# A change to a kernel

A Trainium2 kernel in raw Bass. Each change is traced through the code before it is run; then its result is given, and at the end why.

## The inputs

From the reference program:

~~~python
D_MODEL = 1024
BATCH = 1
SEQ = 512
DEPTH = 2
HEAD_DIM = 64
A_HEADS = 8
A_KV_HEADS = 2
B_GROUPS = ((128, 1), (512, 4), (2048, 16))
B_HEADS_PER_GROUP = 4
B_HEADS = len(B_GROUPS) * B_HEADS_PER_GROUP
GRID_W = 64
ROPE_THETA = 10000.0
Q_BLOCK = 128
N_EXPERTS = 16
N_GROUPS = 4
EXPERTS_PER_GROUP = N_EXPERTS // N_GROUPS
TOP_K = 2
D_EXPERT = 256
LN_EPS = 1e-5
RMS_EPS = 1e-6
DN_ALPHA = (2.0 * DEPTH) ** 0.25
DN_BETA = (8.0 * DEPTH) ** -0.25
A_Q = A_HEADS * HEAD_DIM
A_KV = A_KV_HEADS * HEAD_DIM
B_W = B_HEADS * HEAD_DIM
B_OUT = B_HEADS_PER_GROUP * HEAD_DIM
N_IN = A_Q + 2 * A_KV + 3 * B_W + 2 * D_MODEL
IN_SPLITS = (A_Q, A_Q + A_KV, A_Q + 2 * A_KV, A_Q + 2 * A_KV + B_W,
             A_Q + 2 * A_KV + 2 * B_W, A_Q + 2 * A_KV + 3 * B_W)
EPS = 1e-6
D_FF = 4 * D_MODEL
N_EVEN = (DEPTH + 1) // 2
N_ODD = DEPTH // 2
CHUNK = 128
BLOCK_Q = 128
REL_BUCKETS = 32
REL_MAX_DIST = 128
N_BIAS_HEADS = 8
SSD_D_INNER = D_MODEL
SSD_HEAD_DIM = 64
SSD_GROUPS = 4
def setup_inputs(seed=0):
    out = dict(first_inputs(seed))
    for name, value in second_inputs(seed + 1).items():
        if name != "x":
            out[name + "_2"] = value
    return out
def setup_inputs(seed=0):
    import zlib
    import numpy as np
    out = dict(_drawn_inputs(seed))
    spreads = {}
    factors = {'b_ada': 3.191,
     'q_norm_g': 8.0,
     'k_norm_g': 21.918,
     'router_bias': 2.669,
     'e_conv_b_2': 5.899,
     'e_D_2': 16.072,
     'o_sinks_2': 8.0}
    for name, (base, spread) in spreads.items():
        noise = np.random.default_rng([zlib.crc32(name.encode()), seed]).standard_normal(out[name].shape)
        drawn = base * np.exp(spread * noise) if base else spread * noise
        out[name] = jnp.asarray(drawn.astype(out[name].dtype))
    for name, factor in factors.items():
        out[name] = (out[name] * factor).astype(out[name].dtype)
    return out
~~~

## The kernel

This version passes the check below. Parts that the changes do not touch are left out, as marked.

~~~python
import itertools
import math
from contextlib import ExitStack, contextmanager
import numpy as np
import concourse.bass as bass
from concourse import mybir
F32 = mybir.dt.float32
F32R = mybir.dt.float32r
ALU = mybir.AluOpType
ACT = mybir.ActivationFunctionType
AX = mybir.AxisListType.X
P = 128
S = 512
NT = S // P
D = 1024
KD = D // P
DEPTH = 2
HD = 64
A_HEADS, A_KV = 8, 2
B_HEADS = 12
BG = 4
REACH = 64
CLS = 4
N_EXP, EPG, D_EXP = 16, 4, 256
SIDE = 128
BLOCKS = (2 * S + N_EXP * (P - 1)) // P
# ... lines 27 to 29 left out
LN_EPS, RMS_EPS = 1e-5, 1e-6
HALF = 2048
C_GATE, C_QKD, C_VD = 3072, 768, 2304
SSD_HEADS, SSD_GROUPS, SSD_STATE = 16, 4, 128
RET_HEADS, RET_V = 4, 256
BIAS_W = 640
BIAS_AT = 147456
# ... lines 37 to 39 left out
def fresh(name):
    return f"{name}_{next(_serial)}"
def on_chip(nc, name, shape, dtype=F32, side=None, line=LINE):
    return nc.sbuf_tensor(name, shape, dtype, side=side, align_bytes=line if 4 * math.prod(shape[1:]) >= 512 else 32)
# ... lines 44 to 51 left out
def stage(nc, names):
    nc.reset_free_semaphores(sorted(nc.free_semaphores))
    with ExitStack() as c:
        sems = [c.enter_context(nc.semaphore(fresh(n))) for n in names.split()]
        with nc.Block() as block:
            yield (block, *sems)
        nums = sorted(s.num for s in sems)
        assert nums == list(range(nums[0], nums[-1] + 1))
        nc.multi_engine_barrier(nc.engines, sems_to_clear=range(nums[0], nums[-1] + 1))
def bcast(ap, axis, n):
    u = ap.unsqueeze(axis)
    return u.to_broadcast([n if i == axis else d for i, d in enumerate(u.shape)])
def chain(pe, out, lhs, rhs, ks, first=True, last=True):
    for i, k in enumerate(ks):
        mm = pe.matmul(out, lhs(k), rhs(k), start=first and i == 0, stop=last and i == len(ks) - 1)
    return mm
def chain3(pe, out, lhs, rhs, ks, first=True, last=True):
# ... lines 69 to 74 left out
def warm_up(k, pe, bank, n=12):
    for _ in range(n):
        pe.matmul(k.ps[:, bank, 0:P], k.ident[:], k.ident[:], start=True, stop=True)
class Weights:
    NAMES = "half0_landed half1_landed high_done low_done half_read"
    def __init__(self, k, sems):
        self.k = k
        self.landed, (self.high, self.low, self.read) = sems[0:2], sems[2:5]
# ... lines 83 to 117 left out
def pair_of(nc, c, name, shape, side=None):
    return tuple(c.enter_context(on_chip(nc, fresh(name + e), shape, F32R, side=side, line=2 * LINE)) for e in ("_hi", "_lo"))
def constants():
# ... lines 121 to 124 left out
    row, col = (tok // 64).astype(f), (tok % 64).astype(f)
# ... lines 126 to 130 left out
    band = np.zeros((P, 3, 2, 2, 256), f)
# ... lines 132 to 138 left out
    cls = np.zeros((P, 2, BG, P), f)
# ... lines 140 to 155 left out
    hot = np.zeros((33, BIAS_W), f)
# ... lines 157 to 174 left out
class Core:
    def __init__(self, nc, c, A, K):
        self.nc, self.A, self.K = nc, A, K
        sb = lambda n, s: c.enter_context(on_chip(nc, fresh(n), s, F32))
        self.mod = sb("mod", [P, 48])
        self.cond = sb("cond", [P, 2, KD])
        self.parts = tuple(c.enter_context(on_chip(nc, n, [P, 2, HALF], F32R, line=4 * LINE)) for n in ("w_hi", "w_lo"))
        self.x = sb("x_res", [P, NT, D])
        self.ring = sb("ring", [P, 2, HALF])
        self.ident = sb("ident_sb", [P, P])
        self.ps = c.enter_context(nc.psum_tensor("ps", [P, 8, 512], F32))
        self.sums = nc.dram_tensor("mod_sums", [2, P, 32 * P], F32, kind="Internal").ap()
        self.sums_2 = nc.dram_tensor("mod_sums_2", [2 * DEPTH, P, 24 * P], F32, kind="Internal").ap()
        self.row_moves = [c.enter_context(nc.semaphore(n)) for n in ("rows_scattered", "rows_got0", "rows_got1", "rows_got2", "rows_got3")]
        self.ahead = [c.enter_context(nc.semaphore(n)) for n in ("ahead0_landed", "ahead1_landed")]
        self.ahead_n = 48 * DEPTH
        self.first_units = c.enter_context(nc.semaphore("first_units"))
        self.bias_moved = c.enter_context(nc.semaphore("bias_moved"))
        self.x_moved = c.enter_context(nc.semaphore("x_moved"))
        self.slots_x = nc.dram_tensor("slots_x", [BLOCKS * P, D], F32, kind="Internal").ap()
        self.slots_y = nc.dram_tensor("slots_y", [BLOCKS * P, D], F32, kind="Internal").ap()
        self.scratch = nc.dram_tensor("scratch", [4 * S * D], F32, kind="Internal").ap()
# ... lines 197 to 199 left out
    def load_ahead(self, sp, pairs):
        for i, (dst, src) in enumerate(pairs):
            sp.dma_start(dst, src).then_inc(self.ahead[i], 16)
    def first_halves(self, w, c0, n=512, kt=KD, feature=False):
        raw = lambda i, a, b: self.ring[:, i, 0:a * b].rearrange("p (k n) -> p k n", k=a)
        if feature:
            return [(raw(i, KD, 256), w[:, :, c0 + 256 * i:c0 + 256 * (i + 1)]) for i in range(2)]
        return [(raw(i, kt // 2, n), w[:, kt // 2 * i:kt // 2 * (i + 1), c0:c0 + n]) for i in range(2)]
def split_products(pe, W, u, i, outs, weight, other, ks, weight_left, first=True, last=True):
# ... lines 209 to 217 left out
def feature_unit(k, pe, W, hT, u, b, before=None):
# ... lines 219 to 221 left out
        wv = [W.part(a, i, KD, 256) for a in range(2)]
        split_products(pe, W, u, i, [k.ps[:, 4 * b + 2 * i + m, :] for m in range(2)], lambda a, m, q: wv[a][:, q, m * P:(m + 1) * P],
                       lambda a, m, q: hT[a][:, q, :], range(KD), True).then_inc(W.read, 1)
def token_unit(k, pe, W, hT, u, b, n, kt=KD, before=None):
    for i in range(2):
        if before is not None:
            before(i)
        wv = [W.part(a, i, kt // 2, n) for a in range(2)]
# ... lines 230 to 274 stand in the diff
        @block.tensor
        def _(pe):
            pe.wait_ge(bias_in, 32)
            pe.wait_ge(neg_done, 1)
# ... lines 279 to 305 stand in the diff
    def __init__(self, k, c, sems, which, width):
        self.k, self.which, self.width = k, which, width
        self.landed, (self.sum, self.step) = sems[0:2], sems[2:4]
        self.slots = c.enter_context(on_chip(k.nc, fresh("cols_slots"), [P, 2, KD, width], F32))
        self.acc = c.enter_context(on_chip(k.nc, fresh("cols_acc"), [P, self.COUNT * width], F32))
    def start(self, dve):
        dve.nop().then_inc(self.sum, 2)
    def load(self, sp, s, i, src):
        sp.wait_ge(self.sum, s + 1)
        sp.dma_start(self.slots[:, i], src).then_inc(self.landed[i], 16)
    def work(self, dve, s, i, round_, at):
        V, slot, acc, cond = self.k.nc.vector, self.slots[:, i], self.acc[:, bass.ds(at, self.width)], self.k.cond[:, self.which, :]
        dve.wait_ge(self.landed[i], 16 * round_ + 16)
        V.tensor_scalar(acc, slot[:, 0, :], cond[:, 0:1], None, ALU.mult).then_inc(self.step, 1)
# ... lines 320 to 323 left out
class Handover:
    NAMES = ("row_landed rows_made row_out tile_done y_out half_sq y_sum y_root x_added x_sq x_root in_made turned high_out low_out "
             "gate_out hand_step")
    def __init__(self, k, c, sems, y, out, xn, junk, sums=None, gains=None, rows=None, whole=False, late_rows=None):
        sb = lambda name, s: c.enter_context(on_chip(k.nc, fresh(name), s, F32))
        self.k, self.y, self.out, self.xn, self.junk, self.sums, self.gains, self.whole = k, y, out, xn, junk, sums, gains, whole
# ... lines 330 to 333 left out
            self.raw, self.scale, self.shift = rows or (sb("braw", [6, 512]), sb("scale_row", [P, D]), sb("shift_row", [P, D]))
            self.ones = sb("ones_m", [P, P])
        (self.row_landed, self.rows_made, self.row_out, self.tile_done, self.y_out, self.half_sq, self.y_sum, self.y_root, self.x_added,
         self.x_sq, self.x_root, self.in_made, self.turned, self.high_out, self.low_out, self.gate_out, self.step) = sems
        self.started = 1 if out is None else 2
    def pair(self, t):
        ps = self.k.ps
# ... lines 341 to 345 left out
    def load(self, sp, sums, b, gains):
        if sums is not None:
            sp.dma_start(self.sums, sums).then_inc(self.row_landed, 16)
# ... lines 349 to 351 left out
    def start(self, dve):
        self.k.nc.vector.memset(self.eps[:], RMS_EPS).then_inc(self.step, 1)
        if self.out is not None:
            self.k.nc.vector.memset(self.ones[:], 1.0).then_inc(self.step, 1)
    def row(self, pe, r, bank):
# ... lines 357 to 364 left out
        for r, bank in zip((4, 5), self.gate_banks()):
            mm = self.row(pe, r, bank)
        mm.then_inc(self.rows_made, 1)
    def shift_out(self, act, b0):
        act.wait_ge(self.rows_made, 1)
        self.k.nc.scalar.copy(self.shift[:].rearrange("p (b n) -> p b n", b=2), self.k.ps[:, b0:b0 + 2, :]).then_inc(self.row_out, 1)
    def scale_out(self, dve, b0):
        dve.wait_ge(self.rows_made, 1)
        halves = lambda ap: ap.rearrange("p (b n) -> p b n", b=2)
        self.k.nc.vector.scalar_tensor_tensor(halves(self.scale[:]), self.k.ps[:, b0 + 2:b0 + 4, :], 1.0, halves(self.gains[:, 0, :]),
                                              ALU.add, ALU.mult).then_inc(self.row_out, 1)
# ... lines 376 to 410 left out
    def high(self, act, t):
        act.wait_ge(self.turned, t + 1)
        self.k.nc.scalar.copy(self.four(self.out[0][:, :, t * P:(t + 1) * P]), self.pair(t).rearrange("p b (q n) -> p b q n", n=P)).then_inc(self.high_out, 1)
# ... lines 414 to 423 left out
        V, y, x = self.k.nc.vector, self.y[:, t, :], self.k.x[:, t, :]
# ... lines 425 to 428 left out
    def modulate(self, dve, t, link):
        V, xn = self.k.nc.vector, self.xn[:, t % 2, :]
# ... lines 431 to 451 left out
def by_tile(k, pe, W, u, hand, src, kt):
    half = kt // 2
# ... lines 454 to 518 left out
    link = Link(dve, hand.step)
    link.n = hand.started
# ... lines 521 to 560 left out
class Heads:
    NAMES = "start_done gated sq_made ms_made rooted y_made turned high_out low_out head_step"
    def __init__(self, k, c, sems, src, out, nh, before=None, after=None, column=None, row=None, squares=None):
        sb = lambda name, s: c.enter_context(on_chip(k.nc, fresh(name), s, F32))
        self.k, self.src, self.out, self.nh, self.before, self.after, self.column, self.row = k, src, out, nh, before, after, column, row
        self.sq = sb("head_squares", [P, 2, D]) if squares is None else squares
# ... lines 567 to 569 left out
        self.link = None
# ... lines 571 to 574 left out
    def start(self, dve):
        self.link = Link(dve, self.step)
        self.k.nc.vector.memset(self.eps[:], RMS_EPS).then_inc(self.start_done, 1)
# ... lines 578 to 597 left out
        V, y, m = self.k.nc.vector, self.src[:, t, :], self.ms[:, t, :]
# ... lines 599 to 603 left out
        ins = V.tensor_tensor(self.per_head(y), self.per_head(y), bcast(m, 2, D // self.nh), ALU.mult)
# ... lines 605 to 617 left out
    def high(self, act, t):
        act.wait_ge(self.turned, t + 1)
        dst = self.out[0][:, :, t * P:(t + 1) * P]
        if self.column is None:
            ins = self.k.nc.scalar.copy(dst, self.turned_view(t))
        else:
            ins = self.k.nc.scalar.activation(dst, self.turned_view(t), ACT.Copy, scale=self.column)
        ins.then_inc(self.high_out, 1)
    def low(self, dve, t):
        dve.wait_ge(self.high_out, t + 1)
        V, cols = self.k.nc.vector, slice(t * P, (t + 1) * P)
# ... lines 629 to 633 left out
def norm_projection(k, w, y, first, heads, ahead, next_ahead, hand_of=None):
    nc = k.nc
    half = KD // 2
    with ExitStack() as c:
# ... lines 638 to 641 left out
        H = Heads(k, c, sems[5:15], out=out, **heads)
        y_done, row_in = sems[15:17]
        hand, mod = hand_of(c, sems[17:]) if hand_of is not None else (None, None)
        row = None
        if hand is not None:
            y_done = hand.y_out
            row = c.enter_context(on_chip(nc, fresh("norm_row"), [P, D], F32))
# ... lines 649 to 755 left out
        def _(sp):
            W.came_ahead(sp, ahead)
            sp.wait_ge(W.low, 4)
            k.load_ahead(sp, next_ahead)
        @block.scalar
        def _(act):
            W.split_high(act, 0, 0, 16)
            for q in range(4):
                act.wait_ge(t_done, q + 1)
                nc.scalar.copy(soT[0][:, q, :], k.ps[:, q, :]).then_inc(s_high, 1)
            W.split_high(act, 0, 1, 16)
            hand.shift_out(act, 4)
            hand_over_on_scalar(k, act, hand, ahead + 16)
# ... lines 769 to 809 left out
class SidePieces:
    NAMES = "piece0_landed piece1_landed piece2_landed piece3_landed sum0_stored sum1_stored piece_used piece_step"
    WIDTH, ROWS = 512, 2
    EACH = KD // ROWS
    def __init__(self, k, c, sems, which, src, dst, slots=4):
        self.n = slots
        self.k, self.which, self.src, self.dst = k, which, src, dst
        self.landed, self.stored, (self.used, self.step) = sems[0:4], sems[4:6], sems[6:8]
        self.slots = c.enter_context(on_chip(k.nc, fresh("pieces"), [P, self.n, self.ROWS, self.WIDTH], F32))
        self.acc = c.enter_context(on_chip(k.nc, fresh("piece_sums"), [P, 2, self.WIDTH], F32))
# ... lines 820 to 829 left out
        V, (s, r) = self.k.nc.vector, divmod(j, self.EACH)
        slot, acc, cond = self.slots[:, j % self.n], self.acc[:, s % 2, :], self.k.cond[:, self.which(s), :]
# ... lines 832 to 851 left out
    NAMES = "b_landed sums_landed ones_done b_done sum_done mod_done"
    def __init__(self, k, c, sems, sums, b, n, out, plus_one, gains, acc=None, banks=(6, 7)):
        sb = lambda n_, s: c.enter_context(on_chip(k.nc, fresh(n_), s, F32))
        self.k, self.sums, self.b, self.n, self.out, self.plus_one, self.gains = k, sums, b, n, out, plus_one, gains
        self.b_landed, self.landed, self.ones_done, self.b_done, self.sum_done, self.mod_done = sems
        self.acc = sb("sums", [P, n, P]) if acc is None else acc
        self.raw, self.ones, self.bcol = sb("braw", [n + 16, P]), sb("ones_m", [P, 1]), sb("bcol", [P, n + 16])
        self.banks = banks
        self.nr = n + (16 if gains is not None else 0)
    def start_load(self, sp):
        n = self.n
        if self.sums is not None:
            sp.dma_start(self.acc[:], self.sums).then_inc(self.landed, 16)
        sp.dma_start(self.raw[0:n, :], self.b.rearrange("(j p) -> j p", p=P)).then_inc(self.b_landed, 16)
        if self.gains is not None:
            sp.dma_start(self.raw[n:n + 16, :], self.gains.rearrange("g (k p) -> (g k) p", p=P)).then_inc(self.b_landed, 16)
# ... lines 868 to 880 left out
    def start(self, dve):
        self.k.nc.vector.memset(self.ones[:], 1.0).then_inc(self.ones_done, 1)
    def finish(self, dve, link):
        V, k, n, nr, bcol, out = self.k.nc.vector, self.k, self.n, self.nr, self.bcol, self.out
# ... lines 885 to 894 left out
    NAMES = "router_landed w_split"
    def __init__(self, k, c):
        sb = lambda n, s, t=F32: c.enter_context(on_chip(k.nc, fresh(n), s, t))
        self.k = k
        self.wr, self.wp = sb("wr", [P, KD, N_EXP]), pair_of(k.nc, c, "wr", [P, KD, N_EXP])
        self.rb, self.before = sb("rb", [P, N_EXP]), sb("before_sb", [P, 4, 4])
        self.steps, self.first_of, self.tri = sb("steps", [P, STEPS]), sb("first_of", [P, N_EXP, N_EXP]), sb("tri_sb", [P, P])
    def signals(self, sems):
        self.landed, self.w_split = sems
# ... lines 904 to 912 left out
        V = self.k.nc.vector
# ... lines 914 to 921 left out
def norm_to_hT(k, out, rms, eps, scale, shift, affine=None, store=None, src=None, mod=None, router=None, ahead=None, reload=None):
# ... lines 923 to 927 left out
        sb = lambda n, s: c.enter_context(on_chip(nc, fresh(n), s, F32))
        xn = k.ring[:].rearrange("p b n -> p (b n)").rearrange("p (t d) -> p t d", t=NT)
        ex, st, mv = sb("less_high", [P, 4, S]), sb("stats", [P, NT, 2, 6]), sb("mv", [P, NT, 2])
        tmp, rstd, nb = (sb(n, [P, rounds, NT]) for n in ("var", "rstd", "neg_mean"))
# ... lines 932 to 937 left out
        tail = ModulationTail(k, c, sems[0:6], *mod) if mod is not None else None
# ... lines 939 to 979 left out
            def invert(r, t):
                dve.wait_ge(root_done, r * NT + t + 1)
                f = rstd[:, r, t:t + 1]
                if rms:
                    V.reciprocal(f, f).then_inc(factors, 1)
                else:
                    link(V.reciprocal(f, f))
                    V.scalar_tensor_tensor(nb[:, r, t:t + 1], mv[:, t, 0:1], -1.0, f, ALU.mult, ALU.mult).then_inc(factors, 1)
# ... lines 988 to 1035 left out
            def normalise(r, t):
                act.wait_ge(factors, r * NT + t + 1)
                dst = xn[:, t, :] if r == rounds - 1 and store is None else src[:, t, :]
                if rms:
                    ins = nc.scalar.activation(dst, src[:, t, :], ACT.Copy, scale=rstd[:, r, t:t + 1])
                else:
                    ins = nc.scalar.activation(dst, src[:, t, :], ACT.Identity, scale=rstd[:, r, t:t + 1], bias=nb[:, r, t:t + 1])
                ins.then_inc(normed, 1)
# ... lines 1044 to 1075 left out
                def transposes(t, qs):
                    pe.wait_ge(normed, (rounds - 1) * NT + t + 1)
                    for q in qs:
                        mm = pe.transpose(k.ps[:, q, t * P:(t + 1) * P], xn[:, t, q * P:(q + 1) * P], k.ident[:])
                        if t == NT - 1:
                            mm.then_inc(t_done, 1)
# ... lines 1082 to 1113 left out
        sb = lambda n, s: c.enter_context(on_chip(nc, fresh(n), s, F32))
        v0c = T["v0c"]
# ... lines 1116 to 1124 left out
        side = SidePieces(k, c, sems[5:], lambda s: 0, w_side, side_out, slots=3)
# ... lines 1126 to 1268 left out
                V.tensor_copy(T["qaT"][:, q, :], k.ps[:, q, :]).then_inc(q_out, 1)
            W.done(dve, U - 1, 1)
            for j in (2, 3):
                last = V.tensor_copy(T["vc"][:, j, :, 0:HD], k.ps[:, 4 + j, :].rearrange("p (h d) -> p h d", d=HD))
            link(last)
            dve.wait_ge(t_done, 6)
            link(V.tensor_copy(T["kaT"][:, 1, :], k.ps[:, 1, :]))
def order_v0(k, v0c, v0):
    n = BG * (HD + 1)
    back = k.scratch[0:S * n]
    rows = back.rearrange("(t n) -> t n", n=n)
    v0 = v0[:].rearrange("p c h d -> p c (h d)")
    return [[(back.rearrange("(i f) -> i f", i=P), v0c[:].rearrange("p r h d -> p (r h d)"))],
            [(v0[:, 1:4, :], rows[64:448].rearrange("(c p) n -> p c n", p=P)), (v0[64:P, 0, :], rows[0:64]), (v0[0:64, 4, :], rows[448:512])]]
# ... lines 1283 to 1295 left out
def attention(k, groups, loads=(), space=None, late=(), ahead=None, warm=12, round_at=None):
# ... lines 1297 to 1409 left out
        def _(pool):
            for i in range(N):
                if of_class[i]:
                    pool.wait_ge(max_done, i + 1)
                    x = per_head(sc[:, i % 3], i)
                    nc.gpsimd.tensor_tensor(x, x, bcast(nm(i), 2, width(i)), ALU.add).then_inc(less_done, 1)
# ... lines 1416 to 1766 left out
            def normalise(r, t):
                at = norms.index((r, t)) + 1
                act.wait_ge(var_done, at)
                nc.scalar.activation(rstd[:, r, t:t + 1], var[:, r, t:t + 1], ACT.Sqrt).then_inc(root_done, 1)
                act.wait_ge(factors, at)
                if r and t >= 2:
                    act.wait_ge(turned, t - 1)
                dst = xn[:, t % 2, :] if r else k.x[:, t, :]
                nc.scalar.activation(dst, k.x[:, t, :], ACT.Identity, scale=rstd[:, r, t:t + 1], bias=nb[:, r, t:t + 1]).then_inc(normed, 1)
# ... lines 1776 to 1819 left out
            def invert(r, t):
                dve.wait_ge(root_done, norms.index((r, t)) + 1)
                f = rstd[:, r, t:t + 1]
                link(V.reciprocal(f, f))
                V.scalar_tensor_tensor(nb[:, r, t:t + 1], mv[:, t, 0:1], -1.0, f, ALU.mult, ALU.mult).then_inc(factors, 1)
# ... lines 1825 to 1896 left out
RAW, PARTS, DIRECT = 4, 6, 2
# ... lines 1898 to 1910 left out
def moe(k, l, hT, wg, wu, wd, grow, router, early):
# ... lines 1912 to 1914 left out
    with ExitStack() as c:
# ... lines 1916 to 1926 left out
        nb, start, shift = sb("nb_r", [P, N_EXP]), sb("start_r", [P, N_EXP]), sb("shift_r", [P, N_EXP])
# ... lines 1928 to 1938 left out
        xn = k.ring[:].rearrange("p b n -> p (b n)").rearrange("p (t d) -> p t d", t=NT)
# ... lines 1940 to 1955 left out
        raw_landed, x_landed, y_stored = (raw0, raw1, raw2, raw3), (x0_landed, x1_landed), (y0_stored, y1_stored)
# ... lines 1957 to 2165 left out
        def _(dve):
# ... lines 2167 to 2235 left out
            def split_x(b):
                dve.wait_ge(xh_done, b + 1)
                hi, lo = xT[b % 2]
                V.tensor_tensor(features(lo), k.ps[:, x_bank(b):x_bank(b) + 2, :], features(hi).bitcast(F32), ALU.subtract).then_inc(xs_done, 1)
# ... lines 2240 to 2251 left out
            for b in range(NB + 1):
# ... lines 2253 to 2259 left out
                if v >= 0:
                    dve.wait_ge(ah_done, v + 1)
                    hi, lo = (aT[v % 2][a][:].rearrange("p f n -> p (f n)") for a in range(2))
                    V.tensor_tensor(lo, k.ps[:, 4, 256 * (v % 2):256 * (v % 2 + 1)], hi.bitcast(F32), ALU.subtract).then_inc(al_done, 1)
# ... lines 2264 to 2269 left out
                    dve.wait_ge(sg_done, b + 1)
                    if b >= 2:
                        dve.wait_ge(at_done, b - 1)
                    V.tensor_tensor(act_t[:, b % 2, :], k.ps[:, b % 2, D_EXP:2 * D_EXP], sg[:, b % 2, :], ALU.mult).then_inc(act_done, 1)
            scaled_rows(NB - 1)
            dve.wait_ge(x_scaled, NT)
            for t in range(NT):
                dve.wait_ge(got[t], 32 * l + 32)
# ... lines 2278 to 2329 stand in the diff
    groups = []
    for pair in range(A_HEADS // 2):
        for t in range(NT):
            for h in (2 * pair, 2 * pair + 1):
                p0, g = 64 * (h % 2), h // 4
                head = (T["qaT"][p0:p0 + 64, pair, t * P:(t + 1) * P], T["kaT"][p0:p0 + 64, g, :],
                        [T["kva"][:, j, 128 + 64 * g:192 + 64 * g] for j in range(NT)])
                groups.append(dict(kind="global", heads=[head], out=T["oa"][:, t, h * HD:(h + 1) * HD]))
    return groups
def dilated_groups(T, band, cls):
    groups = []
    for t in range(NT):
        for odd in range(2):
            rows, heads = slice(64 * odd, 64 * odd + 64), []
            for g in range(2):
                for half in range(2):
                    q, kk = (T[n][rows, 2 * g + half, t * P:(t + 1) * P] for n in ("qcT", "kcT"))
                    heads.append((q, kk, [T["vc"][:, t, BG * g + 2 * half + odd, :]]))
            u = T["U12"][:, 2 * t + odd].rearrange("p g h d -> p (g h) d")
            groups.append(dict(kind="dilated", heads=heads, bias=cls[:, odd], out=u[:, :, 0:HD + 1], nm=u[:, :, HD + 1]))
        for odd in range(2):
            rows, heads = slice(64 * odd, 64 * odd + 64), []
            for half in range(2):
                heads.append((T["q0T"][rows, half, t * P:(t + 1) * P], T["k0T"][rows, half, t * P:t * P + 256],
                              [T["v0"][:, t + j, 2 * half + odd, :] for j in range(2)]))
            u = T["U0"][:, 2 * t + odd]
            groups.append(dict(kind="dilated", heads=heads, bias=band[:, 0 if t == 0 else 2 if t == NT - 1 else 1, odd],
# ... lines 2357 to 2366 stand in the diff
    with ExitStack() as c:
        block, *sems, free_act, free_dve, moved = c.enter_context(
            stage(nc, Weights.NAMES + (f" {SidePieces.NAMES}" if side_of is not None else "") + " free_act free_dve moved"))
        W = Weights(k, sems[0:5])
        side = SidePieces(k, c, sems[5:], lambda s: 1, *side_of[1:], slots=slots) if side_of is not None else None
        ST = side_of[0] if side_of is not None else 0
        SJ = ST * SidePieces.EACH
        pieces = lambda u: range(SJ * u // N, SJ * (u + 1) // N)
        @block.sync
        def _(sp):
            def weights(u, i):
                c0, n, major, *_r = plan[u]
                if major == "feature":
# ... lines 2380 to 2386 left out
            for u in range(N):
# ... lines 2388 to 2394 left out
                if u == 1:
                    sp.wait_ge(k.bias_moved, 32)
                    for dst, src in loads:
                        sp.dma_start(dst, src).then_inc(moved, 16)
            if loads:
                sp.wait_ge(moved, 16 * len(loads))
# ... lines 2401 to 2403 left out
        def _(pe):
            W.start_read(pe)
            for u, (c0, n, major, *_r) in enumerate(plan):
# ... lines 2407 to 2411 left out
                elif major == "few":
                    for i in range(2):
                        wv = [W.part(a, i, KD // 2, n) for a in range(2)]
                        split_products(pe, W, u, i, [k.ps[0:n, 4 * (u % 2), :]], lambda a, m, q: wv[a][:, q - 4 * i, :],
                                       lambda a, m, q: hT[a][:, q, :], range(4 * i, 4 * i + 4), True, first=i == 0, last=i == 1).then_inc(W.read, 1)
# ... lines 2417 to 2460 left out
def conv_projection(k, w, hT, xbc, z, T, side_of, ahead):
# ... lines 2462 to 2466 left out
    with ExitStack() as c:
# ... lines 2468 to 2470 left out
        par, tri, ones, dt = T["par"], T["tri"], sb("ones", [P, P]), T["dt"]
        log_decay, nacs, eacs, dte, etot = (T[n] for n in ("log_decay", "nacs", "eacs", "dte", "etot"))
        e, zs, z2, acc, cs = (sb(n, [P, NT, H]) for n in ("e_sp", "z_sp", "z2_sp", "acc_sp", "cs_ss"))
# ... lines 2474 to 2705 left out
def mlp(k, w1, w2, hT, y, ahead, side_of=None, mod=None, next_ahead=None, store=None):
    nc = k.nc
    with ExitStack() as c:
        hid = pair_of(nc, c, "hid", [P, KD, S])
        ex = c.enter_context(on_chip(nc, fresh("hid_exact"), [P, 4, S], F32))
# ... lines 2711 to 2746 left out
        def _(act):
            act.nop().then_inc(W.high, 2)
            for u in range(1, 4 * C):
                W.split_high(act, u, 0, 16 * u + 16)
                if u == 4 * C - 2 and side is not None:
                    hand.shift_out(act, 0)
                W.split_high(act, u, 1, 16 * u + 16)
            hand_over_on_scalar(k, act, hand, ahead + 16)
        @block.gpsimd
        def _(pool):
            W.start_low(pool)
            with pool.Fori(0, C) as ch:
                for j in range(4):
                    for i in range(2):
                        W.split_low(pool, 4 * ch + j, i)
# ... lines 2762 to 2862 left out
        def _(sp):
            k.load_ahead(sp, next_ahead)
# ... lines 2865 to 2998 left out
        def _(sp):
            sp.dma_start(lr[:], bcast(lam, 0, P)).then_inc(in_landed, 16)
            sp.wait_ge(in_landed, 16)
            k.load_ahead(sp, next_ahead)
# ... lines 3003 to 3145 left out
        def _(sp):
            sp.dma_start(dec[:], k.K["ret_decay"]).then_inc(in_landed, 16)
            sp.wait_ge(in_landed, 16)
            k.load_ahead(sp, next_ahead)
        @block.scalar
        def _(act):
            round_ahead(k, act, ahead)
# ... lines 3153 to 3254 left out
            def transposes(x, bank, n):
                for q in range(n):
                    for t in range(NT):
                        mm = pe.transpose(k.ps[:, bank + q, t * P:(t + 1) * P], x(t, q), k.ident[:])
                    mm.then_inc(t_done, 1)
# ... lines 3260 to 3477 left out
~~~

## The check

Each version is built for the chip and then run in the instruction-level simulator with its race detector on. The run must end, and the outputs must be finite and agree with the reference within bounds. A version can fail by a data race, a semaphore race, a deadlock, NaN or inf, wrong values, a read of memory that it has not written, or a refusal by the build. The simulator fills memory that was never written with NaN and refuses most reads of bytes that still belong to an earlier tile.

## Change 1, to the kernel above

~~~diff
--- before.py
+++ after.py
@@ -230,45 +230,49 @@
         split_products(pe, W, u, i, [k.ps[:, 4 * b + t, 0:n] for t in range(NT)], lambda a, t, q: wv[a][:, q - kt // 2 * i, :],
                        lambda a, t, q: hT[a][:, q, t * P:(t + 1) * P], range(kt // 2 * i, kt // 2 * (i + 1)), False,
                        first=i == 0, last=i == 1).then_inc(W.read, 1)
-def start_up(k, x_source, w, b):
+def start_up(k, hT, x_source, w, b, ahead):
     nc, A = k.nc, k.A
     with ExitStack() as c:
-        craw = c.enter_context(on_chip(nc, fresh("craw"), [P, 2, KD], F32))
-        slots = c.enter_context(on_chip(nc, fresh("first_slots"), [P, 4, KD, 512], F32))
-        acc = c.enter_context(on_chip(nc, fresh("first_acc"), [P, 4, 512], F32))
+        sb = lambda n, s: c.enter_context(on_chip(nc, fresh(n), s, F32))
+        craw, slots, acc = sb("craw", [P, 2, KD]), sb("first_slots", [P, 4, KD, 512]), sb("first_acc", [P, 4, 512])
+        braw, bcol, ones = sb("braw", [16, P]), sb("bcol", [P, 16]), sb("ones_m", [P, 1])
+        ex, st, mv = sb("less_high", [P, KD, S]), sb("stats", [P, NT, 2, 6]), sb("mv", [P, NT, 2])
+        var, rstd, nb = (sb(n, [P, NT]) for n in ("var", "rstd", "neg_mean"))
         H = 8
-        hot, rel = c.enter_context(on_chip(nc, fresh("hot"), [33, BIAS_W], F32)), c.enter_context(on_chip(nc, fresh("rel"), [33, H], F32))
-        row = c.enter_context(on_chip(nc, fresh("bias_row"), [H, BIAS_W], F32))
+        hot, rel, row = sb("hot", [33, BIAS_W]), sb("rel", [33, H]), sb("bias_row", [H, BIAS_W])
+        xn = k.ring[:].rearrange("p b n -> p (b n)").rearrange("p (t d) -> p t d", t=NT)
         flat = k.scratch[BIAS_AT:BIAS_AT + H * P * BIAS_W]
         small = k.scratch[BIAS_AT + H * P * BIAS_W:BIAS_AT + H * (P + 1) * BIAS_W]
-        block, in_landed, ident_landed, w0, w1, w2, w3, cond_done, acc_done, bias_in, neg_done, row_done, row_out, step, *sems = c.enter_context(
-            stage(nc, f"in_landed ident_landed w0 w1 w2 w3 cond_done acc_done bias_in neg_done row_done row_out step {ModulationTail.NAMES}"))
-        tail = ModulationTail(k, c, sems, None, b, 16, k.mod, (8,), None, acc=acc[:].rearrange("p i (j n) -> p (i j) n", n=P))
-        landed = (w0, w1, w2, w3)
+        (block, in_landed, ident_landed, b_landed, x0, x1, x2, x3, wa0, wb0, wa1, wb1, wa2, wb2, wa3, wb3, bias_in, neg_done, cond_done, row_done, row_out,
+         ones_done, b_turned, b_done, var_done, root_done, factors, normed, t_done, acc_done, sum_done, mod_done, high_out, near, low_act, low_dve, step) = c.enter_context(
+            stage(nc, "in_landed ident_landed b_landed x0 x1 x2 x3 wa0 wb0 wa1 wb1 wa2 wb2 wa3 wb3 bias_in neg_done cond_done row_done row_out "
+                      "ones_done b_turned b_done var_done root_done factors normed t_done acc_done sum_done mod_done high_out near low_act low_dve step"))
+        x_landed, w_landed = (x0, x1, x2, x3), ((wa0, wb0), (wa1, wb1), (wa2, wb2), (wa3, wb3))
+        blocks = (0, 2, 1, 3)
+        order = (0, 1, 2, 3, 4, 5, 7, 6)
+        act_adds = (0, 1, 2, 5)
+        shift, scale = k.mod[:, 0:KD], k.mod[:, KD:2 * KD]
         @block.sync
         def _(sp):
             for i, name in enumerate(("c", "c_2")):
                 sp.dma_start(craw[:, i, :], A[name].rearrange("a (k p) -> (a p) k", p=P), allow_slow_non_contiguous=True).then_inc(in_landed, 16)
-            for i in range(4):
-                sp.dma_start(slots[:, i], w[:, :, 512 * i:512 * (i + 1)]).then_inc(landed[i], 16)
+            for t in range(NT):
+                sp.dma_start(k.x[:, t, :], x_source[:, t, :]).then_inc(x_landed[t], 16)
             sp.dma_start(k.ident[:], k.K["ident"]).then_inc(ident_landed, 16)
-            tail.start_load(sp)
+            sp.dma_start(braw[:], b.rearrange("(j p) -> j p", p=P)).then_inc(b_landed, 16)
+            for i, s in enumerate(blocks):
+                for half in range(2):
+                    q = slice(4 * half, 4 * half + 4)
+                    sp.dma_start(slots[:, i, q, :], w[:, q, 512 * s:512 * (s + 1)]).then_inc(w_landed[i][half], 16)
+            sp.wait_ge(row_out, 2)
+            sp.dma_start(small.rearrange("(h n) -> h n", h=H), row[:]).then_inc(k.bias_moved, 16)
+            sp.wait_ge(k.bias_moved, 16)
+            sp.dma_start(flat.rearrange("(h p n) -> h p n", p=P, n=BIAS_W), bcast(small.rearrange("(h n) -> h n", h=H), 1, P)).then_inc(k.bias_moved, 16)
+            sp.wait_ge(t_done, KD)
+            k.load_ahead(sp, ahead)
             for t in range(NT):
-                sp.dma_start(k.x[:, t, :], x_source[:, t, :]).then_inc(k.x_moved, 16)
-            sp.wait_ge(ident_landed, 16)
-            sp.wait_ge(tail.b_landed, 16)
-            sp.wait_ge(k.x_moved, 16 * NT)
-        @block.scalar
-        def _(act):
-            act.dma_start(hot[:], k.K["bucket_hot"]).then_inc(bias_in, 16)
-            act.dma_start(rel[0:32, :], A["rel_bias_2"]).then_inc(bias_in, 16)
-            act.wait_ge(in_landed, 32)
-            nc.scalar.activation(k.cond[:], craw[:], ACT.Silu).then_inc(cond_done, 1)
-            act.wait_ge(row_out, 2)
-            act.dma_start(small.rearrange("(h n) -> h n", h=H), row[:]).then_inc(k.bias_moved, 16)
-            act.wait_ge(k.bias_moved, 16)
-            act.wait_ge(acc_done, 4)
-            act.dma_start(flat.rearrange("(h p n) -> h p n", p=P, n=BIAS_W), bcast(small.rearrange("(h n) -> h n", h=H), 1, P)).then_inc(k.bias_moved, 16)
+                sp.wait_ge(x_landed[t], 16)
+                sp.nop().then_inc(k.x_moved, 16)
         @block.gpsimd
         def _(pool):
             nc.gpsimd.memset(rel[32:33, :], NEG).then_inc(neg_done, 1)
@@ -279,27 +283,123 @@
             pe.matmul(k.ps[0:H, 0, :], rel[:], hot[:, 0:512], start=True, stop=True)
             pe.matmul(k.ps[0:H, 1, 0:P], rel[:], hot[:, 512:BIAS_W], start=True, stop=True).then_inc(row_done, 1)
             pe.wait_ge(ident_landed, 16)
-            pe.wait_ge(acc_done, 4)
-            tail.add_up(pe)
+            pe.wait_ge(b_landed, 16)
+            pe.transpose(k.ps[:, 7, 0:16], braw[:], k.ident[0:16, 0:16]).then_inc(b_turned, 1)
+            pe.wait_ge(row_out, 2)
+            pe.wait_ge(b_done, 1)
+            def transposes(t, q):
+                mm = pe.transpose(k.ps[:, q, t * P:(t + 1) * P], xn[:, t, q * P:(q + 1) * P], k.ident[:])
+                if t == NT - 1:
+                    mm.then_inc(t_done, 1)
+            for t in range(NT):
+                pe.wait_ge(normed, t + 1)
+                for q in order[:-1]:
+                    transposes(t, q)
+            pe.wait_ge(ones_done, 1)
+            for i, s in enumerate(blocks):
+                pe.wait_ge(acc_done, i + 1)
+                if i == 2:
+                    pe.wait_ge(mod_done, 1)
+                for j in range(4):
+                    mm = pe.matmul(k.ps[:, 6, 4 * s + j:4 * s + j + 1], acc[:, s, j * P:(j + 1) * P], ones[:], start=True, stop=True)
+                mm.then_inc(sum_done, 1)
+            pe.wait_ge(mod_done, 2)
+            for t in range(NT):
+                transposes(t, 6)
+        @block.scalar
+        def _(act):
+            act.dma_start(hot[:], k.K["bucket_hot"]).then_inc(bias_in, 16)
+            act.dma_start(rel[0:32, :], A["rel_bias_2"]).then_inc(bias_in, 16)
+            act.wait_ge(in_landed, 32)
+            nc.scalar.activation(k.cond[:], craw[:], ACT.Silu).then_inc(cond_done, 1)
+            def normalise(t):
+                act.wait_ge(factors, t + 1)
+                nc.scalar.activation(xn[:, t, :], k.x[:, t, :], ACT.Identity, scale=rstd[:, t:t + 1], bias=nb[:, t:t + 1]).then_inc(normed, 1)
+            for t in range(NT):
+                act.wait_ge(var_done, t + 1)
+                nc.scalar.activation(rstd[:, t:t + 1], var[:, t:t + 1], ACT.Sqrt).then_inc(root_done, 1)
+                if t >= 1:
+                    normalise(t - 1)
+            normalise(NT - 1)
+            def high(i):
+                q = order[i]
+                act.wait_ge(mod_done, 1 if q < 4 else 2)
+                act.wait_ge(t_done, i + 1)
+                nc.scalar.activation(hT[0][:, q, :], k.ps[:, q, :], ACT.Identity, scale=scale[:, q:q + 1], bias=shift[:, q:q + 1]).then_inc(high_out, 1)
+            def add(q):
+                act.wait_ge(near, act_adds.index(q) + 1)
+                nc.scalar.activation(hT[1][:, q, :], ex[:, q, :], ACT.Identity, bias=shift[:, q:q + 1]).then_inc(low_act, 1)
+            for i in range(4):
+                high(i)
+            for q in range(3):
+                add(q)
+            for i in range(4, KD):
+                high(i)
+            add(5)
+            act.wait_ge(high_out, KD)
+            act.wait_ge(low_act, len(act_adds))
         @block.vector
         def _(dve):
             link = Link(dve, step)
             V = nc.vector
-            tail.start(dve)
+            V.memset(ones[:], 1.0).then_inc(ones_done, 1)
             dve.wait_ge(row_done, 1)
             V.tensor_copy(row[:, 0:512], k.ps[0:H, 0, :]).then_inc(row_out, 1)
             V.tensor_copy(row[:, 512:BIAS_W], k.ps[0:H, 1, 0:P]).then_inc(row_out, 1)
+            def invert(t):
+                dve.wait_ge(root_done, t + 1)
+                f = rstd[:, t:t + 1]
+                link(V.reciprocal(f, f))
+                V.scalar_tensor_tensor(nb[:, t:t + 1], mv[:, t, 0:1], -1.0, f, ALU.mult, ALU.mult).then_inc(factors, 1)
+            for t in range(NT):
+                dve.wait_ge(x_landed[t], 16)
+                V.bn_stats(st[:, t, 0, :], k.x[:, t, 0:512])
+                link(V.bn_stats(st[:, t, 1, :], k.x[:, t, 512:D]))
+                link(V.bn_aggr(mv[:, t, :], st[:, t, :, :].rearrange("p a b -> p (a b)")))
+                V.tensor_scalar(var[:, t:t + 1], mv[:, t, 1:2], LN_EPS, None, ALU.add).then_inc(var_done, 1)
+                if t >= 1:
+                    invert(t - 1)
+            invert(NT - 1)
+            dve.wait_ge(b_turned, 1)
+            link(V.tensor_copy(bcol[:], k.ps[:, 7, 0:16]))
+            link(V.tensor_scalar(bcol[:, KD:2 * KD], bcol[:, KD:2 * KD], 1.0, None, ALU.add))
+            dve.nop().then_inc(b_done, 1)
             dve.wait_ge(cond_done, 1)
-            for i in range(4):
-                dve.wait_ge(landed[i], 16)
-                a = acc[:, i, :]
-                link(V.tensor_scalar(a, slots[:, i, 0, :], k.cond[:, 0, 0:1], None, ALU.mult))
-                for q in range(1, KD):
-                    ins = V.scalar_tensor_tensor(a, slots[:, i, q, :], k.cond[:, 0, q:q + 1], a, ALU.mult, ALU.add)
+            def columns(half):
+                dve.wait_ge(sum_done, 2 * half + 2)
+                for a in (4 * half, KD + 4 * half):
+                    ins = V.tensor_tensor(k.mod[:, a:a + 4], k.ps[:, 6, a:a + 4], bcol[:, a:a + 4], ALU.add)
+                    if a < KD:
+                        link(ins)
+                ins.then_inc(mod_done, 1)
+            def less_high(i):
+                q = order[i]
+                dve.wait_ge(high_out, i + 1)
+                ins = V.scalar_tensor_tensor(ex[:, q, :], k.ps[:, q, :], scale[:, q:q + 1], hT[0][:, q, :].bitcast(F32), ALU.mult, ALU.subtract)
+                if q in act_adds:
+                    ins.then_inc(near, 1)
+                else:
+                    link(ins)
+                    V.tensor_scalar(hT[1][:, q, :], ex[:, q, :], shift[:, q:q + 1], None, ALU.add).then_inc(low_dve, 1)
+            for i, s in enumerate(blocks):
+                a = acc[:, s, :]
+                for q in range(KD):
+                    if q % 4 == 0:
+                        dve.wait_ge(w_landed[i][q // 4], 16)
+                    f = k.cond[:, 0, q:q + 1]
+                    ins = V.tensor_scalar(a, slots[:, i, q, :], f, None, ALU.mult) if q == 0 else \
+                        V.scalar_tensor_tensor(a, slots[:, i, q, :], f, a, ALU.mult, ALU.add)
                     if q < KD - 1:
                         link(ins)
                 ins.then_inc(acc_done, 1)
-            tail.finish(dve, link)
+                if i == 2:
+                    columns(0)
+            for i in range(3):
+                less_high(i)
+            columns(1)
+            for i in range(3, KD):
+                less_high(i)
+            dve.wait_ge(low_dve, KD - len(act_adds))
 class SideColumns:
     NAMES = "cols0_landed cols1_landed cols_sum cols_step"
     COUNT = 12
@@ -2278,52 +2378,49 @@
                 for i in range(2):
                     src = k.ring[:, t // 2, (t % 2) * D:(t % 2 + 1) * D] if i == 0 else raw_sep[:, t // 2, (t % 2) * D:(t % 2 + 1) * D]
                     link(V.scalar_tensor_tensor(k.x[:, t, :], src, wts[:, i, t:t + 1], k.x[:, t, :], ALU.mult, ALU.add))
-def first_layer(k, l, last_store):
+def first_layer(k, l, last_store, g1, g2, hT):
     nc, A = k.nc, k.A
     kp = lambda ap: ap.rearrange("l (k p) n -> l p k n", p=P)[l]
     sums, next_sums = k.sums[0], k.sums[1]
     WIDE = SidePieces.WIDTH
-    with ExitStack() as c:
-        sb = lambda n, s: c.enter_context(on_chip(nc, fresh(n), s, F32))
-        g1, g2 = sb("g1row", [P, D]), sb("g2row", [P, D])
-        hT = pair_of(nc, c, "hT", [P, KD, S])
-        with ExitStack() as m:
-            T = {"qa": m.enter_context(on_chip(nc, fresh("qa"), [P, NT, 512], F32))}
-            with ExitStack() as q:
-                sq = lambda n, s: q.enter_context(on_chip(nc, fresh(n), s, F32))
-                T.update(kva=sq("kva", [P, NT, 256]), vc=sq("vc", [P, NT, 2 * BG, HD + 1]), v0=sq("v0", [P, 5, BG, HD + 1]), v0c=sq("v0c", [P, CLS, BG, HD + 1]),
-                         q0T=sq("q0T", [P, 2, S]), k0T=sq("k0T", [P, 2, S + 2 * REACH]), qcT=sq("qcT", [P, 4, S]), kcT=sq("kcT", [P, 4, S]),
-                         qaT=sq("qaT", [P, 4, S]), kaT=sq("kaT", [P, 2, S]))
+    with ExitStack() as m:
+        T = {"qa": m.enter_context(on_chip(nc, fresh("qa"), [P, NT, 512], F32))}
+        with ExitStack() as q:
+            sq = lambda n, s: q.enter_context(on_chip(nc, fresh(n), s, F32))
+            T.update(kva=sq("kva", [P, NT, 256]), vc=sq("vc", [P, NT, 2 * BG, HD + 1]), v0=sq("v0", [P, 5, BG, HD + 1]), v0c=sq("v0c", [P, CLS, BG, HD + 1]),
+                     q0T=sq("q0T", [P, 2, S]), k0T=sq("k0T", [P, 2, S + 2 * REACH]), qcT=sq("qcT", [P, 4, S]), kcT=sq("kcT", [P, 4, S]),
+                     qaT=sq("qaT", [P, 4, S]), kaT=sq("kaT", [P, 2, S]))
+            if l:
                 norm_to_hT(k, hT, False, LN_EPS, k.mod[:, 8:16], k.mod[:, 0:8], ahead=k.first_halves(kp(A["w_in"]), 0))
-                ada = [kp(A["w_ada"]), A["w_ada"][DEPTH - 1].rearrange("(k p) n -> p k n", p=P)]
-                in_projection(k, kp(A["w_in"]), hT, T, A["q_norm_g"][l], A["k_norm_g"][l],
-                              lambda s: ada[0][:, :, 2 * D + s * WIDE:2 * D + (s + 1) * WIDE], lambda s: sums[:, s * WIDE:(s + 1) * WIDE], 48 * l + 16, 64 * l + 64)
-                T["oa"] = T["qa"]
-                sr = lambda n, s: m.enter_context(on_chip(nc, fresh(n), s, F32, side="right"))
-                T.update(U0=sr("U0", [P, 2 * NT, 2, HD + 2]), U12=sr("U12", [P, 2 * NT, 2, 2, HD + 2]))
-                with ExitStack() as b:
-                    work = b.enter_context(on_chip(nc, fresh("work"), [P, 4, 512], F32))
-                    band, cls = (b.enter_context(on_chip(nc, fresh(n), s, F32)) for n, s in (("band", [P, 3, 2, 2, 256]), ("cls", [P, 2, BG, P])))
-                    attention(k, global_groups(T) + dilated_groups(T, band, cls),
-                              loads=[[(band[:], k.K["bias_band"]), (cls[:], k.K["bias_class"]),
-                                      (k.slots_x.rearrange("(b p) d -> p b d", p=P), bcast(k.K["zeros"], 1, BLOCKS))]] + order_v0(k, T["v0c"], T["v0"]),
-                              space=(k.ring[:, 1, :].rearrange("p (a n) -> p a n", a=4), work[:]),
-                              ahead=k.first_halves(kp(A["w_in"]), C_GATE, feature=True)[0:1], round_at=48 * l + 32)
-            first = k.sums_2[0].rearrange("p (l n) -> l p n", l=2)[l]
-            w_first = A["mod_w_2"][0, 0].rearrange("(k p) (l n) -> l p k n", p=P, l=DEPTH)[l]
-            n_next = 2 * D // WIDE
-            at = lambda ap, s: ap[..., s * WIDE:(s + 1) * WIDE]
-            branches(k, kp(A["w_in"]), kp(A["w_branch_a"]), kp(A["w_branch_b"]), kp(A["w_out"]), hT, T,
-                     (sums[:, D:3 * D], A["b_ada"][l][3 * D:5 * D], 16, k.mod[:, 24:40], (8,), None), sums, A["b_ada"][l][2 * D:6 * D], g1, g2, 48 * l + 32,
-                     (lambda s: 0 if s < n_next else 1, lambda s: at(ada[1], s) if s < n_next else at(w_first, s - n_next),
-                      lambda s: at(next_sums, s) if s < n_next else at(first, s - n_next)))
-        with ExitStack() as m:
-            router = Router(k, m)
-            ex = lambda ap, kp: ap.rearrange("l e (p k) n -> l e p k n", k=kp)[l]
-            wg, wu = ex(A["w_exp_gate"], KD), ex(A["w_exp_up"], KD)
-            early = ExpertBuffers(k, m, wg, wu)
-            out_projection(k, hT, kp(A["w_out"]), g1, (A["ln1_g"][l], A["ln1_b"][l]), k.mod[:, 32:40], k.mod[:, 24:32], router, early, 48 * l + 48)
-            moe(k, l, hT, wg, wu, ex(A["w_exp_down"], 2), g2, router, early)
+            ada = [kp(A["w_ada"]), A["w_ada"][DEPTH - 1].rearrange("(k p) n -> p k n", p=P)]
+            in_projection(k, kp(A["w_in"]), hT, T, A["q_norm_g"][l], A["k_norm_g"][l],
+                          lambda s: ada[0][:, :, 2 * D + s * WIDE:2 * D + (s + 1) * WIDE], lambda s: sums[:, s * WIDE:(s + 1) * WIDE], 48 * l + 16, 64 * l + 64)
+            T["oa"] = T["qa"]
+            sr = lambda n, s: m.enter_context(on_chip(nc, fresh(n), s, F32, side="right"))
+            T.update(U0=sr("U0", [P, 2 * NT, 2, HD + 2]), U12=sr("U12", [P, 2 * NT, 2, 2, HD + 2]))
+            with ExitStack() as b:
+                work = b.enter_context(on_chip(nc, fresh("work"), [P, 4, 512], F32))
+                band, cls = (b.enter_context(on_chip(nc, fresh(n), s, F32)) for n, s in (("band", [P, 3, 2, 2, 256]), ("cls", [P, 2, BG, P])))
+                attention(k, global_groups(T) + dilated_groups(T, band, cls),
+                          loads=[[(band[:], k.K["bias_band"]), (cls[:], k.K["bias_class"]),
+                                  (k.slots_x.rearrange("(b p) d -> p b d", p=P), bcast(k.K["zeros"], 1, BLOCKS))]] + order_v0(k, T["v0c"], T["v0"]),
+                          space=(k.ring[:, 1, :].rearrange("p (a n) -> p a n", a=4), work[:]),
+                          ahead=k.first_halves(kp(A["w_in"]), C_GATE, feature=True)[0:1], round_at=48 * l + 32)
+        first = k.sums_2[0].rearrange("p (l n) -> l p n", l=2)[l]
+        w_first = A["mod_w_2"][0, 0].rearrange("(k p) (l n) -> l p k n", p=P, l=DEPTH)[l]
+        n_next = 2 * D // WIDE
+        at = lambda ap, s: ap[..., s * WIDE:(s + 1) * WIDE]
+        branches(k, kp(A["w_in"]), kp(A["w_branch_a"]), kp(A["w_branch_b"]), kp(A["w_out"]), hT, T,
+                 (sums[:, D:3 * D], A["b_ada"][l][3 * D:5 * D], 16, k.mod[:, 24:40], (8,), None), sums, A["b_ada"][l][2 * D:6 * D], g1, g2, 48 * l + 32,
+                 (lambda s: 0 if s < n_next else 1, lambda s: at(ada[1], s) if s < n_next else at(w_first, s - n_next),
+                  lambda s: at(next_sums, s) if s < n_next else at(first, s - n_next)))
+    with ExitStack() as m:
+        router = Router(k, m)
+        ex = lambda ap, kp: ap.rearrange("l e (p k) n -> l e p k n", k=kp)[l]
+        wg, wu = ex(A["w_exp_gate"], KD), ex(A["w_exp_up"], KD)
+        early = ExpertBuffers(k, m, wg, wu)
+        out_projection(k, hT, kp(A["w_out"]), g1, (A["ln1_g"][l], A["ln1_b"][l]), k.mod[:, 32:40], k.mod[:, 24:32], router, early, 48 * l + 48)
+        moe(k, l, hT, wg, wu, ex(A["w_exp_down"], 2), g2, router, early)
     norm_to_hT(k, None, False, LN_EPS, None, None, affine=(A["ln2_g"][l], A["ln2_b"][l]), store=last_store,
                mod=(next_sums[:, 0:2 * D], A["b_ada"][DEPTH - 1][0:2 * D], 16, k.mod, (8,), None))
 def global_groups(T):
@@ -2357,10 +2454,16 @@
                                out=u[:, :, 0:HD + 1], nm=u[:, :, HD + 1]))
     return groups
 def first_block(k):
-    start_up(k, k.A["x"].rearrange("a (i r) d -> (a i) r d", r=CLS), k.A["w_ada"][0].rearrange("(k p) n -> p k n", p=P), k.A["b_ada"][0][0:2 * D])
+    nc, A = k.nc, k.A
     mid = k.scratch[2 * S * D:3 * S * D].rearrange("(i r d) -> r i d", r=CLS, d=D)
-    for l in range(DEPTH):
-        first_layer(k, l, mid)
+    with ExitStack() as c:
+        sb = lambda n, s: c.enter_context(on_chip(nc, fresh(n), s, F32))
+        g1, g2 = sb("g1row", [P, D]), sb("g2row", [P, D])
+        hT = pair_of(nc, c, "hT", [P, KD, S])
+        kp = lambda ap: ap.rearrange("(k p) n -> p k n", p=P)
+        start_up(k, hT, A["x"].rearrange("a (i r) d -> (a i) r d", r=CLS), kp(A["w_ada"][0]), A["b_ada"][0][0:2 * D], k.first_halves(kp(A["w_in"][0]), 0))
+        for l in range(DEPTH):
+            first_layer(k, l, mid, g1, g2, hT)
 def project(k, w, hT, plan, loads=(), side_of=None, slots=3, ahead=None):
     nc = k.nc
     N = len(plan)
~~~

### Trace

1. The diff in order.
   - `start_up` gains `hT` and `ahead`. It allocates `braw`, `bcol`, `ones`, `ex`, statistics tiles, and a view `xn` over `k.ring`.
   - One stage with 36 semaphores replaces the old one plus `ModulationTail`.
   - SP: x in four DMAs, ident, braw, eight weight DMAs, the two bias DMAs, `load_ahead`, and nops on `k.x_moved`.
   - PE: bias row in banks 0 and 1, bias turn in bank 7, transposes in all banks, sums in bank 6.
   - ACT: Silu, Sqrt, normalise, `high`, `add`.
   - DVE: statistics, `bcol`, weighted sums, `columns`, `less_high`.
   - `first_layer` takes `g1, g2, hT` and calls `norm_to_hT` into `hT` only `if l:`. `first_block` owns these tiles.

2. Do the names unpack correctly? The tuple has 3 + 4 + 8 + 5 + 16 = 36 names after `block`, and the two strings list the same 36 in the same order. `w_landed` pairs (wa0, wb0) and so on with both lists interleaved, so no pair is crossed. With the persistent ones the count stays far under 256.

3. SBUF space. Core: 256 + 32768 + 16384 + 16384 + 512 = 66304 bytes. `g1`, `g2`, `hT`: 8192 + 32768. Stage: slots 65536, acc 8192, ex 16384, hot and row 5120, braw 512, about 500 of small tiles. The sum is about 203500 of about 212,800. The value of `LINE` is left out; with 512 the padding brings the end to about 207400, which fits. The last `norm_to_hT` of a layer now runs with 40 KiB more held, but no attention tiles are live there.

4. Start of PE. Banks 0 and 1 take the bias row, and `row_done` sits on the second matmul; MATMULs complete in order. DVE copies both and raises `row_out` to 2. PE turns `braw` [16,128] with `ident[0:16, 0:16]` into bank 7 after `ident_landed` and `b_landed`. Could a transpose overwrite banks 0, 1 or 7 too early? `pe.wait_ge(row_out, 2)` and `pe.wait_ge(b_done, 1)` come first. The `b_done` nop could be suspect, since a nop is no completion signal, but the `tensor_copy` and the add before it are both passed to `link`. `Link` is left out; its use everywhere before dependent reads shows that it waits on `step`.

5. Statistics. For t=0 DVE waits `x_landed[0]`, runs two `bn_stats` (the second linked, and the Vector queue is FIFO), a linked `bn_aggr`, then var. ACT roots t=0, then at t=1 roots 1 and calls `normalise(0)`, needing `factors` 1. DVE at t=1 issues var 2 and then `invert(0)`, so that comes. At t=3 ACT roots 3 and needs `factors` 3 from `invert(2)`, which follows var 4. The last pair needs only `root_done` 4. No cycle. ACT reads of `k.x` are ordered behind the landing through DVE's wait. The reciprocal is linked before `nb` reads it, and `factors` rides on the later instruction.

6. `b_done` follows `invert(3)`, which needs only ACT's root, so PE's wait for it closes nothing circular. PE then takes t=0..3, each after `normed` t+1, over banks 0,1,2,3,4,5,7. At t=3 these give `t_done` 1 to 7 in the order of `order`.

7. Sums. Blocks are (0,2,1,3). i=0 reads `acc[:, 0]` and writes columns 0..3 of bank 6; i=1 writes 8..11; i=2 writes 4..7; i=3 writes 12..15. `start=True` clears written bits across the bank but not data, and each output is a single matmul, so earlier columns keep their values. `columns(0)` waits `sum_done` 2 and reads 0..3 and 8..11: exactly blocks 0 and 2. Does PE write bank 6 during that read? For i=2 PE waits `mod_done` 1, which is on the second add with the first linked. DVE raises `acc_done` 3 before `columns(0)`, and that needs only sums 1 and 2, so neither side is stuck. `columns(1)` waits for 4 and reads 4..7 and 12..15; PE waits `mod_done` 2 before transposing into bank 6.

8. Values of the modulation: column 4s+j holds features 512s+128j on, matching `bcol` column 4s+j. `bcol[:, 8:16]` gets +1, and `scale = k.mod[:, KD:2 * KD]`, as the removed call had. Each weight half is waited for at q=0 and q=4, and each accumulation link but the last waits; the last carries `acc_done`. `cond_done` precedes them.

9. Tail by hand. ACT `high(0..3)` needs `mod_done` 1 and `t_done` 1..4. `add(0..2)` waits `near` 1..3, from `less_high(0..2)`, which need `high_out` 1..3. DVE then runs `columns(1)`, giving `mod_done` 2 for `high(4)`. `less_high(3)` needs `high_out` 4, already issued before `add(0)`. i=5 gives `near` 4, and `add(5)` wants index 3 + 1 = 4. i=6 is q=7 with `t_done` 7; i=7 is q=6 with `t_done` 8, issued last by PE. `low_dve` counts q=3,4,7,6 = 4 = KD - 4. All waits are met.

10. Bank collisions between ACT and DVE: DVE reads bank `order[i]` only after `high_out` i+1, while ACT is by then on a later bank; `add` reads SBUF. DVE in `columns(1)` is on bank 6, and ACT cannot reach 6 before `t_done` 8. PE is in bank 6 only during this phase. Clean.

11. Operands: the DVE instructions take one PSUM input each, ACT scale and bias are [P,1], and `hT` parts are F32R written by ACT or DVE. `ex + shift` equals the value less the high part, so the arithmetic is right. `k.mod` reads on DVE are ordered behind their writes via `mod_done`, ACT and `high_out`.

12. The ring. `load_ahead` overwrites `xn`; it follows `sp.wait_ge(t_done, KD)`, and the eighth increment is on the last transpose of all. It adds 16 to each `k.ahead`, as the removed `norm_to_hT` call did, and `in_projection` takes 16 for l=0. Did the removed call also leave a rounded part? Its body is left out; it took no count to wait for, whereas the rounding callers printed take one.

13. `k.x_moved`: four nops by 16 give 64, the old total, each after its own `x_landed`. `k.bias_moved` reaches 16 before the broadcast reads `small`, and 32 is waited for in `project`. `row` is released after the 16 wait. The bias region ends at 807936 elements, below `mid` at 1048576.

14. `hT` for l=1 reuses the same tile; stage barriers separate old readers from the new `norm_to_hT`. No DMA on a stage semaphore stays unawaited: in, ident, b, x, w and bias all have waits.

15. Nothing found fails. The riskiest access is PE's reuse of bank 6, between column sums and transposes, closed by `pe.wait_ge(mod_done, 1)` and `pe.wait_ge(mod_done, 2)`; next is the ring overwrite, closed by `sp.wait_ge(t_done, KD)`. What remains is hidden state of the removed call and alignment padding. The forecast is a pass.

Verdict before the run: it passes the check (chance of passing: 87 in 100).

### Result

The version passed the check. It also gave the right result on a Trainium2 chip.

## Why change 1 passed

A near version failed with a data race:

~~~text
PsumBankConflict: PSUM bank conflict (core 0): PE WRITE(ps) and the earlier DVE READ(ps) both use PSUM bank 6, partitions 0-31, and nothing orders them: the earlier instruction is DVE instruction #54 and engine PE is only synchronized with DVE instructions through #53.
Prior Instruction I-320 : DVE TensorTensor wait:S[sum_done_53]>=2 out=[dt.float32@mod_0_set:[[48, 128], [1, 4]]] in=[dt.float32@ps_set+3072:[[4096, 128], [1, 4]], dt.float32@bcol_13_set:[[16, 128], [1, 4]]] op=AluOpType.add  update:S[step_59]++1
[cut]
~~~

From that version to this one:

~~~diff
--- before.py
+++ after.py
@@ -299,4 +299,6 @@
             for i, s in enumerate(blocks):
                 pe.wait_ge(acc_done, i + 1)
+                if i == 2:
+                    pe.wait_ge(mod_done, 1)
                 for j in range(4):
                     mm = pe.matmul(k.ps[:, 6, 4 * s + j:4 * s + j + 1], acc[:, s, j * P:(j + 1) * P], ones[:], start=True, stop=True)
~~~

The tightest place is PSUM bank 6. PE writes four column-sum groups there, and DVE reads the bank between them in `columns(0)`.

The third group waits for `acc_done` 3. DVE raises that just before `columns(0)`, so it orders nothing about the adds that follow. The near version had only that wait: its message says PE is synchronized with DVE only through #53, while DVE #54 reads `ps_set+3072`. At four bytes a value, 3072 values is bank 6, column 0. Writing columns 4 to 7 misses the bytes read but not the bank.

The passing version adds `if i == 2:` `pe.wait_ge(mod_done, 1)`. That increment sits on the second add of `columns(0)`, and the first goes through `link`, so both reads are over before PE writes again. No cycle arises, since `columns(0)` needs only `sum_done` 2, from the first two groups. Later, `pe.wait_ge(mod_done, 2)` covers the transposes into the same bank.

The deciding rule is that two engines may not use one bank and quadrant unordered, whatever the columns. The message states it, and the Trainium skill's page "PSUM — Partial Sum Buffer" states it too, adding that the chip does not arbitrate. The near version on a chip: not run.

The trace in hindsight. The forecast was right. Step 7 decided it: it asks whether PE writes bank 6 during the `columns(0)` read, closes that with `mod_done` 1, and shows that the wait makes no cycle. The counts of 36 semaphores, 66304 bytes, four `low_dve` increments and the bias region's end at 807936 all recount. Step 3 rested on an assumed `LINE`, steps 4 and 5 on the unseen `Link`, and step 12 on the unseen body of `norm_to_hT`. The pass settles that the tiles fit and that dropping the first-layer call lost nothing the check needs.

To carry over. When one engine reads part of a PSUM bank between another engine's writes to it, check that the next write waits for a signal that shows the last read is over. A signal raised just before the read does not serve, and disjoint columns do not help.
